# A change to a kernel

A Trainium2 kernel in raw Bass. Each change is traced through the code before it is run; then its result is given, and at the end why.

## The inputs

From the reference program:

~~~python
D_MODEL = 1024
BATCH = 1
SEQ = 512
DEPTH = 1
D_MIX = D_MODEL
HEAD_DIM = 64
GDN_HEADS = (D_MIX // 2) // HEAD_DIM
GDN_WIDTH = GDN_HEADS * HEAD_DIM
CONV_K = 4
CHUNK = 64
SWA_Q_HEADS = (D_MIX // 2) // HEAD_DIM
SWA_KV_HEADS = 2
SWA_GROUP = SWA_Q_HEADS // SWA_KV_HEADS
SWA_Q_WIDTH = SWA_Q_HEADS * HEAD_DIM
SWA_KV_WIDTH = SWA_KV_HEADS * HEAD_DIM
WINDOW = 128
BLOCK = 128
ROPE_THETA = 10000.0
N_GROUPS = 4
EXPERTS_PER_GROUP = 8
N_EXPERTS = N_GROUPS * EXPERTS_PER_GROUP
TOP_K = 2
D_EXPERT = D_MODEL // 4
EPS = 1e-6
IN_WIDTHS = (GDN_WIDTH, GDN_WIDTH, GDN_WIDTH, GDN_WIDTH, GDN_HEADS, GDN_HEADS,
             SWA_Q_WIDTH, SWA_KV_WIDTH, SWA_KV_WIDTH)
IN_WIDTH = sum(IN_WIDTHS)
MIX_OUT_WIDTH = GDN_WIDTH + SWA_Q_WIDTH
HEAD_DIM_2 = 128
HEADS_PER_GROUP = 4
DILATED_GROUPS = ((128, 1), (512, 4), (2048, 16))
N_GROUPS_2 = 3
N_ATTN_HEADS = N_GROUPS_2 * HEADS_PER_GROUP
ATTN_QKV_WIDTH = N_ATTN_HEADS * HEAD_DIM_2
BAND_BLOCK = 128
LRU_WIDTH = D_MODEL
def setup_inputs(seed=0):
    out = dict(first_inputs(seed))
    for name, value in second_inputs(seed + 1).items():
        if name != "x":
            out[name + "_2"] = value
    return out
def setup_inputs(seed=0):
    import zlib
    import numpy as np
    out = dict(_drawn_inputs(seed))
    spreads = {}
    factors = {'q_norm': 5.17,
     'k_norm': 5.405,
     'sinks': 63.76,
     'b_group': 22.529,
     'b_router': 7.832,
     'lru_b_x_2': 8.0,
     'lru_b_a_2': 8.0,
     'ffn2_norm_post_2': 3.785}
    for name, (base, spread) in spreads.items():
        noise = np.random.default_rng([zlib.crc32(name.encode()), seed]).standard_normal(out[name].shape)
        drawn = base * np.exp(spread * noise) if base else spread * noise
        out[name] = __import__('jax').numpy.asarray(drawn.astype(out[name].dtype))
    for name, factor in factors.items():
        out[name] = (out[name] * factor).astype(out[name].dtype)
    return out
~~~

## The kernel

This version passes the check below. Parts that the changes do not touch are left out, as marked.

~~~python
from contextlib import ExitStack
import numpy as np
import concourse.bass as bass
from concourse import mybir
F32 = mybir.dt.float32
F32R = mybir.dt.float32r
I32 = mybir.dt.int32
U32 = mybir.dt.uint32
BF16 = mybir.dt.bfloat16
ALU = mybir.AluOpType
ACT = mybir.ActivationFunctionType
AX_X = mybir.AxisListType.X
P = 128
T = 512
D = 1024
NT = T // P
KD = D // P
HD = 64
H = 8
NPAIR = H // 2
CHUNK = 64
WINW = 2832
QKV = 1536
N_EXP, N_GRP, EPG, F_EXP = 32, 4, 8, 256
CAP = P
# ... lines 26 to 61 left out
    half = HD // 2
# ... lines 63 to 77 left out
    at, where = 0, {}
# ... lines 79 to 91 left out
POSITION_CONSTANTS, WHERE = constants()
def build(nc, a, const_dram, out):
    ctx = ExitStack()
    with ctx:
        memory = ctx.enter_context(ExitStack())
        def sb(name, shape, dt=F32):
# ... lines 98 to 102 left out
        SUCCESSOR = {
# ... lines 104 to 110 left out
            "l_abs": ("g_abs", 1), "l_exp": ("g_exp", 1), "l_c": ("g_ss", 1), "l_scan": ("g_X", 10 * c),
            "l_conv": ("g_Xs", 10 * c), "m_attn": ("g_w", v), "l_gate_ps": ("g_nw", v), "l_gates": ("g_v", v),
            "l_tanh": ("g_vnew", v), "last_low": ("g_out", v), "l_sqrt": ("g_o_taken", v), "m_attn_ps": ("g_osq", NT),
# ... lines 114 to 126 stand in the diff
            "wo_high": ("h_high", 80 + KD), "wo_low": ("h_low", 16 + KD), "o_turned": ("wab_loaded", 16),
            "o_high": ("qkv_taken", 12), "o_low": ("g_scaled", 1), "p1_low_dve": ("brow_stored", 48), "out1_half": ("p1_low_dve", 52),
            "x1_new": ("rows_loaded", 128),
            "g_parts": ("brow_ps", 1), "g_normed": ("brow_ready", 1), "skv_taken": ("const_loaded", 16),
            "g_beta": ("vectors2_loaded", 128), "g_Tt": ("silu_done", 12), "g_Tm": ("qkv_turned", 12), "ada_turned": ("conv_done", 12), "ffn2_high": ("ffn1_high", 33), "ffn2_low": ("ffn1_low", 33),
            "ffn1_raw0": ("ada_loaded0", 16), "ffn1_raw1": ("ada_loaded1", 16), "ffn1_raw2": ("ada_loaded2", 16),
            "ffn2_raw0": ("ada_loaded3", 16), "ffn2_raw1": ("ada_loaded4", 16), "ffn2_raw2": ("ada_loaded5", 16),
            "out_stored": ("ada_loaded6", 16), "tables_loaded": ("ada_loaded7", 16), "g_exps": ("ada1_ps", 1),
# ... lines 135 to 137 left out
        def S(name):
            if name in SUCCESSOR:
                return S(SUCCESSOR[name][0])
            if name not in sems:
                sems[name] = ctx.enter_context(nc.semaphore(name))
            return sems[name]
        tally = {}
        def nxt(e, name, by=1):
            key = (str(e.engine), name)
            tally[key] = tally.get(key, before(name)) + by
            e.wait_ge(S(name), tally[key])
# ... lines 149 to 154 left out
        def con(name):
            at, n = WHERE[name]
            return K[:, at:at + n]
        ident, ones, eps = con("ident"), con("ones"), con("eps")
# ... lines 159 to 162 left out
        cols1 = sb("cols1", [P, 120])
# ... lines 164 to 177 left out
        for name, shape in tensors[:-1] + [("hid_high", [P, HID]), ("hid_low", [P, HID]), ("between", [P, HI_AT - 2 * HID]),
                                           ("hT_high", [P, KD * T])]:
            split[name] = typed.enter_context(nc.sbuf_tensor(name + "_split", shape, F32R))
        typed.close()
        for name, shape in tensors[:-1] + [("low_end", [P, 8192]), ("expert_out", [P, 8192]), ("small_end", [P, 2616]),
                                           ("places", [P, 4096]), ("h2_low", [P, 4096])]:
            view = ctx.enter_context(nc.sbuf_tensor(name + "_moe", shape, F32R))
            split.setdefault(name, view)
        bank = [ctx.enter_context(nc.psum_tensor(f"bank{i}", [P, 512], F32)) for i in range(8)]
        def region(at, width, pattern=None, base=None, **kw):
            r = (A if base is None else base)[:, at:at + width]
            return r.rearrange(pattern, **kw) if pattern else r
        hflat = hT[:, :, :].rearrange("p k t -> p (k t)")
        ROWS = {}
        at = 0
# ... lines 193 to 196 left out
        def row(name):
            at, n = ROWS[name]
            return rows[:, at:at + n]
        SLOTS = []
        FIRST = {}
# ... lines 202 to 241 left out
        def load(sp, first, count):
            for i in range(first, first + count):
                if i >= RING:
# ... lines 245 to 247 left out
                    sp.wait_ge(S("slots_used"), free)
                src = SLOTS[i]
                n = src.shape[-1]
                view = ring[:, i % RING, 0:src.shape[1] * n].rearrange("p (k n) -> p k n", n=n)
                sp.dma_start(view, src).then_inc(loaded[i % RING], 16)
# ... lines 253 to 256 left out
        VEC1 = [("b_ada", 48), ("norm_mix", 8), ("norm_ffn", 8), ("c", 8), ("conv_w", 48)]
# ... lines 258 to 264 left out
        def col(c, table):
            at = 0
            for name, n in table:
                if name == c:
                    return at, n
                at += n
# ... lines 271 to 286 left out
        def act_small(act):
            at, _ = WHERE["bucket0"]
# ... lines 289 to 294 left out
        def act_rows(act):
            for name, (at, n) in ROWS.items():
                src = a[name][0:1, :].broadcast_to([P, n])
                act.dma_start(rows[:, at:at + n], src).then_inc(S("rows_loaded"), 16)
            act.dma_start(wab, w_in[:, 2048:2064].rearrange("(k p) n -> p k n", p=P)).then_inc(S("wab_loaded"), 16)
        def pe_small(pe):
            nxt(pe, "ident_loaded", 16)
            nxt(pe, "vectors_loaded", 16 * len(VEC1))
            pe.transpose(bank[0][:, 0:120], vec1[0:120, :], ident[0:120, 0:120]).then_inc(S("vectors_turned"), 1)
            nxt(pe, "vectors2_loaded", 16 * len(VEC2))
            pe.transpose(bank[1][:, 0:88], vec2[0:88, :], ident[0:88, 0:88]).then_inc(S("vectors_turned"), 1)
        def dve_small(dve):
            nxt(dve, "vectors_turned")
            dve.tensor_copy(cols1[:, :], bank[0][:, 0:120]).then_inc(S("columns_ready"), 1)
            nxt(dve, "vectors_turned")
            dve.tensor_copy(cols2[:, :], bank[1][:, 0:88])
        def act_c(act):
            nxt(act, "columns_ready")
            at, n = col("c", VEC1)
            act.activation(cact[:, :], cols1[:, at:at + n], ACT.Silu).then_inc(S("cact_ready"), 1)
        ada_w = region(6144, 16384, "p (i k n) -> p i k n", i=8, n=256)
        ada_acc = region(22528, 2048, "p (i n) -> p i n", i=8)
# ... lines 317 to 334 left out
        def dve_ada1(dve, slots):
            for i in slots:
# ... lines 337 to 344 left out
                mm.then_inc(S("ada_sums"), 1)
# ... lines 346 to 363 left out
        def act_ada2(act, u):
            if u % 2 == 0:
                nxt(act, "ada_ps")
                act.activation(ada_row[0:1, :], bank[7][0:1, 0:256], ACT.Copy).then_inc(S("ada_taken"), 1)
        def pe_ada2_turn(pe, u):
# ... lines 369 to 378 left out
            if u % 2 == 1:
                mm.then_inc(S("slots_used"), 2)
            if u == 15:
                pe.drain().then_inc(S("ada_turned"), 1)
        def dve_ada2_part(dve, u):
# ... lines 384 to 386 left out
            acc = ada_sum[:, i % 2, :]
            if u % 2 == 0:
                dve.wait_ge(loaded[s % RING], 16 * (s // RING + 1))
                if i >= 2:
                    dve.wait_ge(S("slots_used"), FIRST["ada2"] + 2 * i - 2)
# ... lines 392 to 395 left out
            if u % 2 == 1:
                mm.then_inc(S("ada_acc"), 1)
# ... lines 398 to 406 left out
        def act_hT(act, scale, shift):
            nxt(act, "mod_ready")
            for k in range(KD):
                nxt(act, "x_turned")
                if k % 2 == 0:
                    act.activation(hT[:, k, :], bank[k][:, :], ACT.Identity, bias=shift[:, k:k + 1],
                                   scale=scale[:, k:k + 1])
                    act.drain()
                    act.activation(h_hi[:, k, :], hT[:, k, :], ACT.Copy).then_inc(S("h_high"), 1)
                else:
                    act.activation(h_hi[:, k, :], bank[k][:, :], ACT.Identity, bias=shift[:, k:k + 1],
                                   scale=scale[:, k:k + 1]).then_inc(S("h_high"), 1)
# ... lines 419 to 441 left out
        def pe_turn1_last(pe):
            nxt(pe, "mod_ready")
            for t in range(NT):
                mm = pe.transpose(bank[KD - 1][:, t * P:(t + 1) * P], xn1[:, t, (KD - 1) * P:KD * P], ident)
# ... lines 446 to 449 left out
        convT = region(0, QKV // P * T, "p (m t) -> p m t", t=T)
        qkv = region(6144, NT * QKV, "p (t n) -> p t n", n=QKV)
        kbG = region(12288, 2048, "p (t n) -> p t n", n=512)
        z = region(14336, 2048, "p (t n) -> p t n", n=512)
        mixed = region(16384, 4096, "p (t n) -> p t n", n=D)
# ... lines 455 to 464 stand in the diff
        P1_HI = [region(6144, 2048, base=split["hid_high"]), region(8192, 2048, base=split["hid_high"]),
                 region(12288 - HID, 2048, base=split["hid_low"]), region(14336 - HID, 2048, base=split["hid_low"])]
        skv_hi = region(0, 2176, "p (k n) -> p k n", base=split["hid_high"], n=272)
        ab_lo = region(2176, 128, "p (k n) -> p k n", base=split["hid_high"], n=16)
        SKV, Z = FIRST["skv"], FIRST["z"]
        def p1_hi(s, n):
            if s == SKV:
                return skv_hi[:, :, 0:256]
            if s >= Z:
# ... lines 474 to 479 left out
        def act_p1(act, s):
            n = SLOTS[s].shape[-1]
            act.wait_ge(loaded[s % RING], 16 * (s // RING + 1))
            if s >= Z:
                act.wait_ge(S("slots_used"), P1[7 + s - Z] + 1)
            elif s - 1 >= 4:
                old = s - 4 if s - 5 >= SKV else s - 5
                act.wait_ge(S("slots_used"), old + 1)
            if s == SKV:
                nxt(act, "wab_loaded", 16)
                act.activation(skv_hi[:, :, 256:272], wab, ACT.Copy)
            act.activation(p1_hi(s, n), slot_view(s, n), ACT.Copy).then_inc(S("p1_high"), 1)
        def p1_low(e, s, done):
            n = SLOTS[s].shape[-1]
            e.wait_ge(S("p1_high"), s + 1 + before("p1_high"))
            w = slot_view(s, n)
            parts = 1 if done == "p1_low_dve" else 4
            k = w.shape[1] // parts
            for q in range(parts):
                c = slice(q * k, q * k + k)
                i = e.tensor_tensor(p1_lo(s, n)[:, c, :], w[:, c, :], p1_hi(s, n)[:, c, :].bitcast(F32), ALU.subtract)
            if s == SKV:
                i = e.tensor_tensor(ab_lo, wab, skv_hi[:, :, 256:272].bitcast(F32), ALU.subtract)
            i.then_inc(S(done), 1)
        def need_low(pe, s):
            nxt(pe, "p1_low_dve" if s < SKV or s >= Z else "p1_low_pool")
        def pe_gemm_n(pe, s, banks, first=False):
            for half in range(2):
# ... lines 508 to 519 left out
                mm.then_inc(S("slots_used"), 1)
        def tokens(k, t):
            return hT[:, k, t * P:(t + 1) * P]
        def pe_proj1(pe):
# ... lines 524 to 534 left out
            mm.then_inc(S("slots_used"), 1)
            for i in range(NM // 2):
                s = FIRST["qkv"] + i
# ... lines 538 to 555 stand in the diff
            for s in range(SKV, SKV + 3):
                act_p1(act, s)
            nxt(act, "proj1_done")
            act.activation(g_beta, b_in, ACT.Sigmoid).then_inc(S("g_beta"), 1)
# ... lines 560 to 611 stand in the diff
            i.then_inc(S("sq_taken"), 1)
            dve_angles(dve)
            dve.wait_ge(S("slots_used"), FIRST["skv"] + 1)
            for t in range(NT):
                i = dve.tensor_copy(ab[:, t, :], bank[2 + t][:, 256:272])
            i.then_inc(S("proj1_done"), 1)
            for t in range(NT):
                i = dve.tensor_copy(skv[:, t, :], bank[2 + t][:, 0:256])
            i.then_inc(S("skv_taken"), 1)
            for m in range(NM):
                dve_conv1(dve, m)
                if m == 0:
# ... lines 624 to 663 stand in the diff
            r = small[:, at:at + width]
            return r.rearrange(pattern, **kw) if pattern else r
        pos_i = sm(0, NT).bitcast(I32)
        pos_f = sm(4, NT)
        cos = region(26960, 128, "p (t f) -> p t f", t=NT)
# ... lines 669 to 674 stand in the diff
        sq4 = sq.rearrange("p t (h e) -> p t h e", e=HD)
        sk3 = skv[:, :, 0:128]
# ... lines 677 to 681 left out
        q_T = region(0, 2048, "p (j t) -> p j t", base=hflat, t=T)
        k_T = region(2048, 1024, "p (g t) -> p g t", base=hflat, t=T)
        Pw = region(23616, 1024, "p (b i k) -> p b i k", b=2, i=2)
# ... lines 685 to 694 left out
        def dve_swa_sums(dve):
            nxt(dve, "w_squares")
            dve.tensor_reduce(w_ss[:, :, 0:H], squares_q.rearrange("p t (h e) -> p t h e", e=HD), AX_X, ALU.add)
            dve.tensor_reduce(w_ss[:, :, H:NW], squares_k.rearrange("p t (h e) -> p t h e", e=HD), AX_X, ALU.add)\
               .then_inc(S("w_ss"), 1)
        def dve_angles(dve):
# ... lines 701 to 707 left out
            dve.tensor_scalar(turns, ang, 1.0 / TWO_PI, ROUND, ALU.mult, ALU.add)
            dve.drain()
            dve.tensor_scalar(turns, turns, ROUND, None, ALU.subtract)
            for c in (C1, C2, C3):
                dve.drain()
                dve.scalar_tensor_tensor(ang, turns, -c, ang, ALU.mult, ALU.add)
            dve.drain()
            dve.tensor_scalar(ang, ang, NEAR_PI, -NEAR_PI, ALU.min, ALU.max)
            dve.drain()
# ... lines 717 to 753 stand in the diff
                    dve.tensor_tensor(x2, u[2], u[3], ALU.add)
                else:
                    for i in range(2):
                        dve.tensor_tensor(kk[:, t, :, i, 0:half], u[0], u[1], ALU.subtract)
# ... lines 758 to 783 stand in the diff
            return (n - 1, 2 * P) if n else (0, P)
        def pe_swa(pe):
            def scores(u):
                n, j = UNITS[u]
# ... lines 788 to 793 stand in the diff
                                   k_T[r, j // 2, n0 * P:n0 * P + w], start=True, stop=True)
                mm.then_inc(S("w_scores"), 1)
            def turn(u):
                n, j = UNITS[u]
                nxt(pe, "w_p")
                for i in range(2):
                    for b in range(span(n)[1] // P):
                        mm = pe.transpose(bank[4 + u % 2][:, (2 * i + b) * P:(2 * i + b + 1) * P],
                                          Pw[:, u % 2, i, b * P:(b + 1) * P], ident)
                mm.then_inc(S("w_p_turned"), 1)
            def values(u):
                n, j = UNITS[u]
# ... lines 806 to 809 left out
                for i in range(2):
                    h = 2 * j + i
                    for b in range(w // P):
                        mm = pe.matmul(bank[6][:, h * HD:(h + 1) * HD], PwT[:, u % 2, i, b * P:(b + 1) * P],
# ... lines 814 to 825 stand in the diff
                    values(u - 1)
            values(len(UNITS) - 1)
            pe_ada2_turn(pe, 15)
        def dve_swa(dve):
            mask = con("window")
            for u, (n, j) in enumerate(UNITS):
                _, w = span(n)
                c = slice(2 * u, 2 * u + 2)
                nxt(dve, "w_scores")
# ... lines 835 to 842 stand in the diff
                dve.drain()
# ... lines 844 to 852 stand in the diff
            c = slice(8 * n, 8 * n + 8)
            dve.wait_ge(S("w_values"), 4 * (n + 1))
            dve.wait_ge(S("w_p"), 4 * (n + 1))
            dve.tensor_tensor(w_den[:, c], w_den[:, c], w_es[:, c], ALU.add)
            dve.drain()
            dve.reciprocal(w_es[:, c], w_den[:, c])
            dve.drain()
            dve.tensor_tensor(mixed[:, n, 512:1024].rearrange("p (h e) -> p h e", e=HD),
                              bank[6][:, :].rearrange("p (h e) -> p h e", e=HD),
                              w_es[:, c].unsqueeze(2).broadcast_to([P, H, HD]), ALU.mult)\
               .then_inc(S("w_o_taken"), 1)
# ... lines 864 to 891 left out
        g_u, g_e, g_s, g_z, g_q, g_g, g_beta, g_G, g_expG, g_kdec, g_ea = (th(216 + 32 * i) for i in range(11))
        g_dec = sm(568, 32, "p (t c j) -> p t c j", t=NT, c=2)
        g_ss = sm(600, 64, "p (t h) -> p t h", t=NT)
# ... lines 895 to 898 left out
        qg = region(0, 2048, "p (t n) -> p t n", t=NT)
        kb = region(2048, 2048, "p (t n) -> p t n", t=NT)
        kdec = region(4096, 2048, "p (t n) -> p t n", t=NT)
        qn, kn, vb = (qkv[:, :, 512 * i:512 * i + 512] for i in range(3))
# ... lines 903 to 933 left out
        def dve_gdn_abs(dve):
# ... lines 935 to 937 left out
            dve.scalar_tensor_tensor(g_s, g_u, -1.0, g_u, ALU.mult, ALU.max).then_inc(S("g_abs"), 1)
        def dve_gdn_gate(dve):
# ... lines 940 to 943 left out
            dve.scalar_tensor_tensor(g_g, g_s, -1.0, g_ea, ALU.mult, ALU.mult).then_inc(S("g_ready"), 1)
        def scaled(e, dst, src, by):
            for t in range(NT):
                i = e.tensor_tensor(dst[:, t, :].rearrange("p (h e) -> p h e", e=HD),
                                    src[:, t, :].rearrange("p (h e) -> p h e", e=HD),
                                    by[:, t, :].unsqueeze(2).broadcast_to([P, H, HD]), ALU.mult)
            return i
        def dve_gdn_prep(dve):
            nxt(dve, "g_sums")
            dve.tensor_copy(g_G, bank[6][:, 0:32].rearrange("p (t h) -> p t h", t=NT))
            dve.drain()
            dve.tensor_tensor(g_kdec, bank[6][:, 32:64].rearrange("p (t h) -> p t h", t=NT), g_G, ALU.subtract)\
               .then_inc(S("g_G"), 1)
            nxt(dve, "g_squares")
            dve.tensor_reduce(g_ss, squares.rearrange("p t (h e) -> p t h e", e=HD), AX_X, ALU.add)\
               .then_inc(S("g_ss"), 1)
            nxt(dve, "g_roots")
            dve.reciprocal(g_ss, g_r)
# ... lines 962 to 972 stand in the diff
            nxt(pool, "qkv_taken", 3 * NT)
            scaled(pool, vb, vb, g_beta)
            nxt(pool, "g_normed")
            nxt(pool, "g_exps")
            scaled(pool, kdec, kn, g_kdec)
# ... lines 978 to 983 stand in the diff
        def act_gdn_prep(act):
            act.drain()
            act.activation(squares, qkv[:, :, 0:1024], ACT.Square).then_inc(S("g_squares"), 1)
            nxt(act, "g_G")
            act.activation(g_expG, g_G, ACT.Exp)
            act.activation(g_kdec, g_kdec, ACT.Exp)
            for c in range(2):
                for i in range(2):
                    r = slice(64 * i, 64 * i + 64)
                    src = bank[6][r, 64 + 32 * c:96 + 32 * c].rearrange("p (t j i) -> p t j i", t=NT, i=2)
                    act.activation(g_dec[r, :, c, :], src[:, :, :, i], ACT.Exp)
            act.drain().then_inc(S("g_exps"), 1)
            nxt(act, "g_ss")
            act.activation(g_r, g_ss, ACT.Sqrt, bias=eps).then_inc(S("g_roots"), 1)
        def pe_gdn_sums(pe):
# ... lines 999 to 1002 left out
            mm.then_inc(S("g_sums"), 1)
# ... lines 1004 to 1052 left out
        def pe_values_gdn(pe, t, c):
            rc = slice(64 * c, 64 * c + 64)
            if c == 0:
                pe.wait_ge(S("g_T_odd"), ODD_AT[t, "qg"])
# ... lines 1057 to 1111 left out
        def act_wo(act, i):
            act.wait_ge(loaded[wo_at(i)], 16 * ((FIRST["w_out"] + i) // RING + 1))
# ... lines 1114 to 1162 left out
        def pe_w_out(pe):
# ... lines 1164 to 1171 left out
            for t in range(NT):
                for half in range(2):
# ... lines 1174 to 1179 left out
                    else:
                        mm.then_inc(S("slots_used"), 4)
# ... lines 1182 to 1221 left out
        def act_o_root(act, t0, t1):
            act.wait_ge(S("g_oss"), t1)
            act.activation(g_or[:, t0:t1, :], g_os[:, t0:t1, :], ACT.Sqrt, bias=eps, scale=1.0 / HD)
            act.drain().then_inc(S("g_oroot"), 1)
        def act_end_step(act, s):
# ... lines 1227 to 1230 left out
            if 24 <= s < 24 + NT:
                act.activation(z[:, s - 24, :], z[:, s - 24, :], ACT.Silu).then_inc(S("z_silu"), 1)
            if s == LAST + 1:
                for k in range(4):
                    nxt(act, "swa_turned")
                    act.activation(swaT_hi[:, k, :], bank[SWA_BANKS[k]][:, :], ACT.Copy).then_inc(S("swa_high"), 1)
# ... lines 1237 to 1293 left out
        def pe_gdn(pe):
            for s in range(N_STEP):
# ... lines 1296 to 1306 left out
                for u in units(s, TURN, X1):
# ... lines 1308 to 1317 left out
                    if p == GROW:
# ... lines 1319 to 1324 left out
                        pe.wait_ge(S("g_U"), u + 1)
# ... lines 1326 to 1541 left out
        def act_h2T(act, t, scale, shift):
            nxt(act, "x_turned")
            for k in range(4):
                i = act.activation(hT[:, k, t * P:(t + 1) * P], bank[2 * t][:, k * P:(k + 1) * P], ACT.Identity,
                                   bias=shift[:, k:k + 1], scale=scale[:, k:k + 1])
# ... lines 1547 to 1560 left out
        SLOTS_ = 2 * T
        xn2 = region(6144, 2048, "p (b n) -> p b n", b=2)
        h2_high = region(0, 4096, "p (t n) -> p t n", base=split["low_end"], t=NT)
        h2_low = region(0, 4096, "p (t n) -> p t n", base=split["h2_low"], t=NT)
        h2tok = region(8192, 4096, "p (t n) -> p t n", t=NT)
        iota_wide = region(12288, SLOTS_)
# ... lines 1567 to 1579 left out
        def mr(at, width, pattern=None, **kw):
# ... lines 1581 to 1608 left out
        w_row = mr(0, SLOTS_ + CAP)
# ... lines 1610 to 1787 left out
            dve.tensor_tensor(r_wl, r_w, r_wh.bitcast(F32), ALU.subtract).then_inc(S("w_split"), 1)
# ... lines 1789 to 2144 left out
        def three(pe, dst, left, right, start, stop):
            for n, (l, r) in enumerate(((0, 0), (0, 1), (1, 0))):
                mm = pe.matmul(dst, left[l], right[r], start=start and n == 0, stop=stop and n == 2)
            return mm
# ... lines 2149 to 2205 left out
        def pe_xT(pe, t, at=ALL_BANKS):
# ... lines 2207 to 2255 left out
        def act_rows_in(act, post_name, pre_name, after=None):
# ... lines 2257 to 2261 left out
        def turned_of(t, half, at=(0, 2, 4, 6)):
# ... lines 2263 to 2283 left out
        def act_xT(act, t, at=ALL_BANKS):
# ... lines 2285 to 2333 left out
        def dve_xT(dve, t, at=ALL_BANKS):
# ... lines 2335 to 2364 left out
        tables = [region(20608, 1024, "p (h k) -> p h k", h=4), region(21632, 512, "p (h k) -> p h k", h=4),
# ... lines 2366 to 2370 left out
        brow_dram = [nc.dram_tensor(f"bias_rows{g}", (4, BIAS[g][1]), F32, kind="Internal").ap() for g in range(3)]
# ... lines 2372 to 2395 left out
        def act_tables(act):
            for g, (w, n) in enumerate(BIAS):
                src = bass.AP(brow_dram[g].tensor, 0, [[1, P], [n, 4], [1, w]])
# ... lines 2399 to 2407 left out
        MIX = FIRST["q0"]
# ... lines 2409 to 2412 left out
        def sp_mix(sp):
            for n in range(N_MIX):
                sp.wait_ge(S("slots_used"), MIX + n - 2)
                src = SLOTS[MIX + n]
# ... lines 2417 to 2669 left out
        def dve_mix(dve):
# ... lines 2671 to 2688 left out
            for n in range(REC_W, OUT2):
# ... lines 2690 to 2695 left out
                dve.drain().then_inc(S("m_merged"), 1)
# ... lines 2697 to 2736 left out
        def dve_combine(dve):
# ... lines 2738 to 2746 left out
            dve.drain().then_inc(S("c_diff"), 1)
# ... lines 2748 to 2768 left out
            dve.drain().then_inc(S("attn_ready"), 1)
        def act_combine(act):
# ... lines 2771 to 2773 left out
            act.drain().then_inc(S("c_exp"), 1)
# ... lines 2775 to 2779 left out
        def pe_combine(pe):
# ... lines 2781 to 2784 left out
            mm.then_inc(S("attn_turned"), 1)
# ... lines 2786 to 2792 left out
        merged_hi.append(region(10240, T, base=split["hid_high"]))
# ... lines 2794 to 2803 left out
        def col2(name, i):
            at, _ = col(name, VEC2)
            return cols2[:, at + i:at + i + 1]
        A_BANKS = (6, 7, 2, 3, 4, 5)
        def pe_lru(pe):
# ... lines 2809 to 2811 left out
            for m in range(KD):
# ... lines 2813 to 2815 left out
                for which in range(2):
# ... lines 2817 to 2820 left out
                    if which == 0 and m == KD - 1:
                        mm.then_inc(S("slots_used"), 1)
                if m < KD - 1:
                    mm.then_inc(S("l_gate_ps"), 1)
                else:
                    mm.then_inc(S("slots_used"), 1)
        def pe_attn(pe):
            for i in range(4):
                w = mix_raw(pe, ATTN + i)
                for j in range(2):
# ... lines 2831 to 2840 left out
                    else:
                        mm.then_inc(S("slots_used"), 1)
        def act_lru(act):
            nxt(act, "l_c")
            for m in range(KD):
# ... lines 2846 to 2848 left out
                else:
                    act.wait_ge(S("slots_used"), MIX + LRU + 2)
# ... lines 2851 to 2856 left out
            for m in range(KD):
                act.activation(l_t[:, m, :], l_t[:, m, :], ACT.Tanh, scale=l_c[:, m:m + 1]).then_inc(S("l_tanh"), 1)
# ... lines 2859 to 2862 left out
        def act_coefficients(act):
            nxt(act, "l_abs")
            act.activation(l_e, l_z, ACT.Exp, scale=-1.0).then_inc(S("l_exp"), 1)
        def dve_coefficients(dve):
            at, _ = col("lru_a_param_2", VEC2)
# ... lines 2868 to 2878 left out
        def dve_attn(dve, ms):
            for m in ms:
                if m % 2 == 0:
                    nxt(dve, "m_attn_ps")
                else:
                    dve.wait_ge(S("slots_used"), MIX + ATTN + m // 2 + 1)
# ... lines 2885 to 2915 left out
        def pe_out2(pe):
# ... lines 2917 to 2932 left out
            for i in range(2):
# ... lines 2934 to 2938 left out
                mm.then_inc(S("slots_used"), 1)
            w = [down(i) for i in (2, 3)]
            for t in range(NT):
                for half in range(2):
# ... lines 2943 to 2947 left out
                    else:
                        mm.then_inc(S("slots_used"), 2)
# ... lines 2950 to 2961 left out
        def _(sp):
# ... lines 2963 to 2979 left out
        def _(act):
# ... lines 2981 to 2987 left out
            nxt(act, "rows_loaded", 16 * len(ROWS))
            act.wait_ge(S("x_turned"), 1)
            act.wait_ge(S("ada_sums"), 2)
            for s in (0, 1):
# ... lines 2992 to 2999 stand in the diff
            act_gdn(act)
            act_router_weights(act)
# ... lines 3002 to 3018 left out
            act_rows_in(act, "ffn2_norm_post_2", None, FIRST["ffn2"] + 2 * NPAIRS)
            act_last(act, FIRST["ffn2_down"] + NPAIRS)
        @block.tensor
        def _(pe):
# ... lines 3023 to 3025 left out
            pe_turn1(pe)
            pe_ada1(pe, 1, 7)
# ... lines 3028 to 3035 stand in the diff
            nxt(pe, "g_scaled")
# ... lines 3037 to 3056 left out
        def _(dve):
# ... lines 3058 to 3087 left out
            dve_between(dve, 1.0)
            dve_ffn(dve, "ffn2")
# ... lines 3090 to 3096 stand in the diff
            pool_route(pool)
            pool_ffn(pool, "ffn1")
# ... lines 3099 to 3115 left out
~~~

## The check

Each version is built for the chip and then run in the instruction-level simulator with its race detector on. The run must end, and the outputs must be finite and agree with the reference within bounds. A version can fail by a data race, a semaphore race, a deadlock, NaN or inf, wrong values, a read of memory that it has not written, or a refusal by the build. The simulator fills memory that was never written with NaN and refuses most reads of bytes that still belong to an earlier tile.

## Change 1, to the kernel above

~~~diff
--- before.py
+++ after.py
@@ -114,13 +114,13 @@
             "ffn1_free": ("g_Ml", 10 * c), "ffn1_gu": ("g_T", 12 * c),
             "ffn1_sg": ("g_Y", 10 * c), "ffn2_free": ("g_state", v - 1), "ffn2_gu": ("g_kk", v), "ffn2_sg": ("g_kq", v),
             "f_squares": ("w_ss", 1), "f_ss": ("w_roots", 1), "f_root": ("angles", 1), "post_loaded": ("rotation", 1),
-            "c_diff": ("g_U", v), "c_exp": ("g_Grow", v), "attn_ready": ("g_oroot", 2), "attn_turned": ("w_turned", 1),
+            "c_diff": ("g_U", v), "c_exp": ("g_Grow", v), "attn_ready": ("g_oroot", 2), "attn_turned": ("w_turned", 1 + NPAIR),
             "attnT_ready": ("w_kT", 1), "rec_ready": ("w_qk", 1),
             "m_sigmoids": ("g_roots", 1), "l_mixed": ("g_diff", v), "l_rec": ("g_decay", v),
             "rec_high": ("w_squares", 1),
             "rest_low": ("btab_ones", 1),
-            "rest_raw1": ("sq_taken", 1), "rest_raw2": ("proj1_done", 1), "m_merged": ("g_G", 1), "ada_taken": ("conv_in", 12), "ada_acc": ("vectors_turned", 2), "w_recip": ("columns_ready", 1), "w_normed": ("cact_ready", 1),
-            "h2_low": ("g_squares", 1), "w_split": ("g_ready", 1), "w_row_ps": ("g_sums", 1), "w_row": ("w_qT", 1), "iota_wide": ("ada_sums", 5),
+            "rest_raw1": ("sq_taken", 1), "rest_raw2": ("proj1_done", 1), "m_merged": ("g_G", 1), "ada_taken": ("conv_in", 12), "ada_acc": ("vectors_turned", 2),
+            "h2_low": ("g_squares", 1), "w_split": ("g_ready", 1), "w_row_ps": ("g_sums", 1), "w_row": ("w_qT", NPAIR), "iota_wide": ("ada_sums", 5),
             "p1_high": ("x_loaded", 64), "tile_done": ("p1_high", 75), "m_high": ("r_wexp", 1), "m_low": ("r_taken", 1), "xT_high": ("g_MT", 8), "hT_low": ("g_X1", 8),
             "p1_low_pool": ("buckets_loaded", 32), "swa_turned": ("p1_low_pool", 39), "swa_high": ("qkvT_ps", 6), "swa_low": ("positions_loaded", 16),
             "h_high": ("vectors_loaded", 80), "h_low": ("ident_loaded", 16),
@@ -455,10 +455,11 @@
         ab = region(20480, 64, "p (t n) -> p t n", n=16)
         sq = region(20544, 2048, "p (t n) -> p t n", n=512)
         skv = region(22592, 1024, "p (t n) -> p t n", n=256)
-        convin = region(23616, 1040, "p (b t) -> p b t", b=2)
         xn1 = region(24656, 4096, "p (t n) -> p t n", n=D)
         junk1 = region(1024, D)
-        convacc = region(24656, 1024, "p (b t) -> p b t", b=2)
+        convacc = region(23616, 2048, "p (b t) -> p b t", b=4)
+        CONV_BANKS = (6, 7, 0, 1)
+        V_BANKS = (7, 0, 1, 6)
         NM = QKV // P
         h_hi = region(16384 - HID, 4096, "p (k t) -> p k t", base=split["hid_low"], t=T)
         h_lo = split["hT"]
@@ -538,18 +539,26 @@
                 need_low(pe, s)
                 w = (p1_hi(s, 256), p1_lo(s, 256))
                 for j in range(2):
-                    if i > 0:
-                        nxt(pe, "conv_in")
+                    m = 2 * i + j
+                    if m >= 4:
+                        nxt(pe, "conv_done")
                     for k in range(KD):
-                        mm = three(pe, bank[j][:, :], [x[:, k, j * P:(j + 1) * P] for x in w],
+                        mm = three(pe, bank[CONV_BANKS[m % 4]][:, :], [x[:, k, j * P:(j + 1) * P] for x in w],
                                    (h_hi[:, k, :], h_lo[:, k, :]), k == 0, k == KD - 1)
                     if j == 0:
                         mm.then_inc(S("qkvT_ps"), 1)
-                mm.then_inc(S("slots_used"), 1)
+                    else:
+                        mm.then_inc(S("slots_used"), 1)
+                    if m == 8:
+                        nxt(pe, "skv_taken")
+                        pe_qkv(pe, 0, (2, 3, 4, 5))
+                    if m == 10:
+                        nxt(pe, "qkv_taken", NT)
+                        pe_qkv(pe, 1, (2, 3, 4, 5))
+            nxt(pe, "conv_done")
             pe_gdn_sums(pe)
-            nxt(pe, "conv_in", 2)
         def pe_z(pe):
-            nxt(pe, "skv_taken")
+            nxt(pe, "qkv_taken", NT)
             pe_gemm_n(pe, FIRST["z"], bank[2:6])
         def act_proj1(act):
             act.activation(g_ea, row("a_log").unsqueeze(1).broadcast_to([P, NT, H]), ACT.Exp)
@@ -560,52 +569,56 @@
             nxt(act, "skv_taken")
             act.activation(squares_q, sq, ACT.Square)
             act.activation(squares_k, sk3, ACT.Square).then_inc(S("w_squares"), 1)
+            at, _ = col("conv_w", VEC1)
             for m in range(NM):
                 i, j = m // 2, m % 2
                 if j == 0:
                     nxt(act, "qkvT_ps")
                 else:
                     act.wait_ge(S("slots_used"), FIRST["qkv"] + i + 1)
-                if m >= 2:
-                    nxt(act, "conv_done")
-                act.activation(convin[:, j, 3:3 + T], bank[j][:, :], ACT.Copy).then_inc(S("conv_in"), 1)
+                if m >= 4:
+                    nxt(act, "silu_done")
+                act.activation(convacc[:, m % 4, :], bank[CONV_BANKS[m % 4]][:, :], ACT.Identity, bias=con("zero"),
+                               scale=cols1[:, at + 36 + m:at + 37 + m]).then_inc(S("conv_in"), 1)
                 if j == 0 and i < 4:
                     act_p1(act, FIRST["qkv"] + i + 2)
+                if m == NM - 3:
+                    act_p1(act, Z)
                 if m == NM - 1:
-                    act_p1(act, Z)
                     act_p1(act, Z + 1)
                 if m >= 2:
-                    act.activation(convT[:, m - 2, :], convacc[:, j, :], ACT.Silu).then_inc(S("silu_done"), 1)
+                    act_silu(act, m - 2)
                 if m == 2:
+                    nxt(act, "g_abs")
+                    act.activation(g_e, g_s, ACT.Exp, scale=-1.0).then_inc(S("g_exp"), 1)
+                if m == 3:
                     nxt(act, "w_ss")
                     act.activation(w_r, w_ss, ACT.Sqrt, bias=eps, scale=1.0 / HD).then_inc(S("w_roots"), 1)
-                if m == 3:
+                if m == 4:
                     nxt(act, "angles")
                     act.activation(sin, ang, ACT.Sin)
                     act.activation(cos, turns, ACT.Sin).then_inc(S("rotation"), 1)
-                if m == 4:
-                    nxt(act, "g_abs")
-                    act.activation(g_e, g_s, ACT.Exp, scale=-1.0).then_inc(S("g_exp"), 1)
+                if m == 8:
+                    act_qkv(act, 0, (2, 3, 4, 5))
+                if m == 10:
+                    act_qkv(act, 1, (2, 3, 4, 5))
             for m in (NM - 2, NM - 1):
-                nxt(act, "conv_done")
-                act.activation(convT[:, m, :], convacc[:, m % 2, :], ACT.Silu).then_inc(S("silu_done"), 1)
+                act_silu(act, m)
+        def act_silu(act, m):
+            nxt(act, "conv_done")
+            act.activation(convT[:, m, :], convacc[:, m % 4, :], ACT.Silu).then_inc(S("silu_done"), 1)
         def dve_conv1(dve, m):
             at, _ = col("conv_w", VEC1)
-            j = m % 2
+            acc, src = convacc[:, m % 4, :], bank[CONV_BANKS[m % 4]]
             nxt(dve, "conv_in")
-            if m >= 2:
-                nxt(dve, "silu_done")
-            dve.drain()
-            dve.tensor_scalar(convacc[:, j, :], convin[:, j, 3:3 + T], cols1[:, at + 36 + m:at + 37 + m],
-                              None, ALU.mult)
             for tap in range(3):
-                dve.drain()
+                d = 3 - tap
                 w = cols1[:, at + 12 * tap + m:at + 12 * tap + m + 1]
-                i = dve.scalar_tensor_tensor(convacc[:, j, :], convin[:, j, tap:tap + T], w,
-                                             convacc[:, j, :], ALU.mult, ALU.add)
+                i = dve.scalar_tensor_tensor(acc[:, d:T], src[:, 0:T - d], w, acc[:, d:T], ALU.mult, ALU.add)
+                if tap < 2:
+                    dve.drain()
             i.then_inc(S("conv_done"), 1)
         def dve_proj1(dve):
-            dve.memset(convin[:, :, 0:3], 0.0)
             dve.wait_ge(S("slots_used"), FIRST["sq"] + 2)
             for t in range(NT):
                 i = dve.tensor_copy(sq[:, t, :], bank[t][:, :])
@@ -624,40 +637,35 @@
                     dve_swa_sums(dve)
                 if m == 1:
                     dve_gdn_abs(dve)
-                if m == 2:
-                    nxt(dve, "w_roots")
-                    dve.reciprocal(w_ss, w_r).then_inc(S("w_recip"), 1)
-                if m == 5:
+                if m == 3:
                     dve_gdn_gate(dve)
-                if m == 8:
-                    nxt(dve, "w_normed")
-                    nxt(dve, "rotation")
-                if 8 <= m < 8 + NT:
-                    dve_rope(dve, m - 8)
-            dve.drain().then_inc(S("w_qk"), 1)
-            for s in (Z, Z + 1):
-                p1_low(dve, s, "p1_low_dve")
+                if m == 4:
+                    dve_swa_prep(dve)
+                if 6 <= m < 9:
+                    dve_rope(dve, m - 6)
+                if m == 9:
+                    p1_low(dve, Z, "p1_low_dve")
+                if m == 10:
+                    dve_rope(dve, NT - 1)
+                    dve.drain().then_inc(S("w_qk"), 1)
+            p1_low(dve, Z + 1, "p1_low_dve")
         def dve_z(dve):
             dve.wait_ge(S("slots_used"), FIRST["z"] + 2)
             for t in range(NT):
                 i = dve.tensor_copy(z[:, t, :], bank[2 + t][:, :])
             i.then_inc(S("z_taken"), 1)
-        def pe_qkv(pe):
-            nxt(pe, "silu_done", NM)
-            for t in range(NT):
-                for g in range(3):
-                    b = bank[(3 * t + g) % 2]
-                    if 3 * t + g >= 2:
-                        nxt(pe, "qkv_taken")
-                    for m in range(4):
-                        mm = pe.transpose(b[:, m * P:(m + 1) * P], convT[:, 4 * g + m, t * P:(t + 1) * P], ident)
-                    mm.then_inc(S("qkv_turned"), 1)
-        def act_qkv(act):
-            for t in range(NT):
-                for g in range(3):
-                    nxt(act, "qkv_turned")
-                    act.activation(qkv[:, t, 512 * g:512 * g + 512], bank[(3 * t + g) % 2][:, :], ACT.Copy)\
-                       .then_inc(S("qkv_taken"), 1)
+        def pe_qkv(pe, g, banks):
+            nxt(pe, "silu_done", 4)
+            for t in range(NT):
+                for m in range(4):
+                    mm = pe.transpose(bank[banks[t]][:, m * P:(m + 1) * P], convT[:, 4 * g + m, t * P:(t + 1) * P],
+                                      ident)
+                mm.then_inc(S("qkv_turned"), 1)
+        def act_qkv(act, g, banks):
+            for t in range(NT):
+                nxt(act, "qkv_turned")
+                act.activation(qkv[:, t, 512 * g:512 * g + 512], bank[banks[t]][:, :], ACT.Copy)\
+                   .then_inc(S("qkv_taken"), 1)
         small = region(28880, 1216)
         NW = H + 2
         def sm(at, width, pattern=None, **kw):
@@ -669,6 +677,8 @@
         sin = region(27088, 128, "p (t f) -> p t f", t=NT)
         ang = region(27216, 128, "p (t f) -> p t f", t=NT)
         turns = region(27344, 128, "p (t f) -> p t f", t=NT)
+        rope_c1, rope_s2 = (region(26704 + 128 * i, 128, "p (t f) -> p t f", t=NT) for i in range(2))
+        rope_s1, rope_c2 = ang, turns
         w_ss = sm(8, 40, "p (t h) -> p t h", t=NT)
         w_r = sm(48, 40, "p (t h) -> p t h", t=NT)
         w_mx, w_nmx, w_den, w_es = (sm(88 + 32 * i, 32) for i in range(4))
@@ -717,37 +727,39 @@
             dve.scalar_tensor_tensor(turns, ang, -1.0, ang, ALU.mult, ALU.min)
             dve.drain()
             dve.tensor_scalar(turns, turns, float(np.pi / 2), None, ALU.add).then_inc(S("angles"), 1)
-        def pool_swa_prep(pool):
-            for s in range(SKV, FIRST["qkv"] + 4):
+        def pool_p1(pool):
+            for s in range(SKV, Z):
                 p1_low(pool, s, "p1_low_pool")
-            nxt(pool, "w_recip")
-            for t in range(NT):
-                k4 = sk3[:, t, :].rearrange("p (h e) -> p h e", e=HD)
-                pool.tensor_tensor(sq4[:, t], sq4[:, t], w_ss[:, t, 0:H].unsqueeze(2).broadcast_to([P, H, HD]), ALU.mult)
-                pool.tensor_tensor(k4, k4, w_ss[:, t, H:NW].unsqueeze(2).broadcast_to([P, 2, HD]), ALU.mult)
-            p1_low(pool, FIRST["qkv"] + 4, "p1_low_pool")
-            nxt(pool, "rows_loaded", 16 * len(ROWS))
-            pool.drain()
-            for t in range(NT):
-                k4 = sk3[:, t, :].rearrange("p (h e) -> p h e", e=HD)
-                pool.tensor_tensor(sq4[:, t], sq4[:, t], row("q_norm").unsqueeze(1).broadcast_to([P, H, HD]), ALU.mult)
-                i = pool.tensor_tensor(k4, k4, row("k_norm").unsqueeze(1).broadcast_to([P, 2, HD]), ALU.mult)
-            i.then_inc(S("w_normed"), 1)
-            p1_low(pool, FIRST["qkv"] + 5, "p1_low_pool")
+        def dve_swa_prep(dve):
+            nxt(dve, "w_roots")
+            dve.reciprocal(w_ss, w_r)
+            nxt(dve, "rotation")
+            half = HD // 2
+            shape = [P, NT, half]
+            norm = row("q_norm")
+            for x, c, n in ((rope_c1, cos, 0), (rope_s2, sin, half), (rope_s1, sin, 0), (rope_c2, cos, half)):
+                dve.tensor_tensor(x, c, norm[:, n:n + half].unsqueeze(1).broadcast_to(shape), ALU.mult)
+            dve.drain()
+            dve.tensor_scalar(w_ss[:, :, 0:H], w_ss[:, :, 0:H], HD ** -0.5, None, ALU.mult)
+            for t in range(NT):
+                for g in range(2):
+                    k = sk3[:, t, HD * g:HD * g + HD]
+                    dve.scalar_tensor_tensor(k, k, w_ss[:, t, H + g:H + g + 1], row("k_norm"), ALU.mult, ALU.mult)
+            dve.drain()
         def dve_rope(dve, t):
             half = HD // 2
             for heads, src in ((H, sq4[:, t]), (2, sk3[:, t, :].rearrange("p (h e) -> p h e", e=HD))):
                 shape = [P, heads, half]
-                c = cos[:, t, :].unsqueeze(1).broadcast_to(shape)
-                s = sin[:, t, :].unsqueeze(1).broadcast_to(shape)
+                tables = (rope_c1, rope_s2, rope_s1, rope_c2) if heads == H else (cos, sin, sin, cos)
+                c1_, s2_, s1_, c2_ = (x[:, t, :].unsqueeze(1).broadcast_to(shape) for x in tables)
                 x1, x2 = src[:, :, 0:half], src[:, :, half:HD]
                 base = 27472 if heads == H else 28496
                 u = [region(base + heads * half * i, heads * half, "p (h f) -> p h f", f=half) for i in range(4)]
                 dve.drain()
-                dve.tensor_tensor(u[0], x1, c, ALU.mult)
-                dve.tensor_tensor(u[1], x2, s, ALU.mult)
-                dve.tensor_tensor(u[2], x1, s, ALU.mult)
-                dve.tensor_tensor(u[3], x2, c, ALU.mult)
+                dve.tensor_tensor(u[0], x1, c1_, ALU.mult)
+                dve.tensor_tensor(u[1], x2, s2_, ALU.mult)
+                dve.tensor_tensor(u[2], x1, s1_, ALU.mult)
+                dve.tensor_tensor(u[3], x2, c2_, ALU.mult)
                 dve.drain()
                 if heads == H:
                     dve.tensor_tensor(x1, u[0], u[1], ALU.subtract)
@@ -758,26 +770,30 @@
                         dve.tensor_tensor(kk[:, t, :, i, half:HD], u[2], u[3], ALU.add)
                 if t >= 1:
                     dve.drain()
+        Q_BANKS = (4, 5, 7, 0)
         def pe_swa_turn(pe):
             nxt(pe, "w_qk")
             nxt(pe, "z_taken")
-            for j in range(NPAIR):
-                for t in range(NT):
-                    pe.transpose(bank[j][:, t * P:(t + 1) * P], sq[:, t, j * P:(j + 1) * P], ident)
             for g in range(2):
                 for t in range(NT):
-                    mm = pe.transpose(bank[4 + g][:, t * P:(t + 1) * P],
+                    mm = pe.transpose(bank[2 + g][:, t * P:(t + 1) * P],
                                       kk[:, t, g].rearrange("p i e -> p (i e)"), ident)
             mm.then_inc(S("w_turned"), 1)
+            for j in range(NPAIR):
+                if j >= 2:
+                    nxt(pe, "qkv_taken")
+                for t in range(NT):
+                    mm = pe.transpose(bank[Q_BANKS[j]][:, t * P:(t + 1) * P], sq[:, t, j * P:(j + 1) * P], ident)
+                mm.then_inc(S("w_turned"), 1)
         def dve_swa_turn(dve):
             nxt(dve, "w_turned")
             for j in range(NPAIR):
-                dve.tensor_copy(q_T[:, j, :], bank[j][:, :])
-            dve.drain().then_inc(S("w_qT"), 1)
+                nxt(dve, "w_turned")
+                dve.tensor_copy(q_T[:, j, :], bank[Q_BANKS[j]][:, :]).then_inc(S("w_qT"), 1)
         def act_swa_turn(act):
             nxt(act, "w_turned")
             for g in range(2):
-                act.activation(k_T[:, g, :], bank[4 + g][:, :], ACT.Copy)
+                act.activation(k_T[:, g, :], bank[2 + g][:, :], ACT.Copy)
             act.drain().then_inc(S("w_kT"), 1)
         UNITS = [(n, j) for n in range(NT) for j in range(NPAIR)]
         def span(n):
@@ -788,6 +804,8 @@
                 n0, w = span(n)
                 if u >= 2:
                     nxt(pe, "w_s_taken")
+                if u < NPAIR:
+                    nxt(pe, "w_qT")
                 for i in range(2):
                     r = slice(64 * i, 64 * i + 64)
                     mm = pe.matmul(bank[2 * (u % 2) + i][:, 0:w], q_T[r, j, n * P:(n + 1) * P],
@@ -814,12 +832,13 @@
                                        skv[:, n0 + b, 128 + HD * (h // 4):128 + HD * (h // 4) + HD],
                                        start=(b == 0), stop=(b == w // P - 1))
                 mm.then_inc(S("w_values"), 1)
-            nxt(pe, "w_qT")
             nxt(pe, "w_kT")
+            nxt(pe, "qkv_taken", 2)
             scores(0)
+            scores(1)
             for u in range(len(UNITS)):
-                if u + 1 < len(UNITS):
-                    scores(u + 1)
+                if u + 2 < len(UNITS):
+                    scores(u + 2)
                 turn(u)
                 pe_ada2(pe, u)
                 if u:
@@ -835,8 +854,8 @@
                 if u >= 2:
                     nxt(dve, "w_p_turned")
                 for i in range(2):
-                    s = dve.scalar_tensor_tensor(Pw[:, u % 2, i, 0:w], bank[2 * (u % 2) + i][:, 0:w], HD ** -0.5,
-                                                 mask[:, 2 * P - w:2 * P], ALU.mult, ALU.add)
+                    s = dve.scalar_tensor_tensor(Pw[:, u % 2, i, 0:w], bank[2 * (u % 2) + i][:, 0:w],
+                                                 w_ss[:, n, 2 * j + i:2 * j + i + 1], mask[:, 2 * P - w:2 * P], ALU.mult, ALU.add)
                 s.then_inc(S("w_s_taken"), 1)
                 dve.drain()
                 dve.tensor_reduce(w_mx[:, c], Pw[:, u % 2, :, 0:w], AX_X, ALU.max)
@@ -844,9 +863,9 @@
                 dve.tensor_tensor(w_mx[:, c], w_mx[:, c], row("sinks")[:, 2 * j:2 * j + 2], ALU.max)
                 dve.drain()
                 dve.tensor_scalar(w_nmx[:, c], w_mx[:, c], -1.0, None, ALU.mult).then_inc(S("w_max"), 1)
+                if n >= 1 and j == 1:
+                    outputs(dve, n - 1)
                 dve_ada2_part(dve, u)
-                if u >= 1 and u % NPAIR == 0:
-                    outputs(dve, n - 1)
             outputs(dve, NT - 1)
             dve_ada2(dve)
         def outputs(dve, n):
@@ -962,11 +981,8 @@
             dve.drain()
             dve.tensor_scalar(g_ss[:, :, 0:H], g_ss[:, :, 0:H], HD ** -0.5, None, ALU.mult)
             dve.drain()
-            scaled(dve, kn, kn, g_ss[:, :, H:2 * H]).then_inc(S("g_normed"), 1)
-            scaled(dve, qn, qn, g_ss[:, :, 0:H])
-            dve.drain()
-            nxt(dve, "g_exps")
-            scaled(dve, qg, qn, g_expG)
+            scaled(dve, kn, kn, g_ss[:, :, H:2 * H])
+            scaled(dve, qn, qn, g_ss[:, :, 0:H]).then_inc(S("g_normed"), 1)
             dve.drain().then_inc(S("g_scaled"), 1)
         def pool_gdn_prep(pool):
             nxt(pool, "g_beta")
@@ -978,6 +994,7 @@
             scaled(pool, kb, kn, g_beta)
             pool.drain()
             scaled(pool, kbG, kb, g_expG)
+            scaled(pool, qg, qn, g_expG)
             pool.memset(state, 0.0)
             pool.memset(vnew, 0.0)
             pool.drain().then_inc(S("g_parts"), 1)
@@ -2992,8 +3009,8 @@
                 act_p1(act, s)
             act_hT(act, c1(8), c1(0))
             act_proj1(act)
-            act_qkv(act)
             act_gdn_prep(act)
+            act_qkv(act, 2, V_BANKS)
             act_swa_turn(act)
             act_swa(act)
             meet(act)
@@ -3028,8 +3045,9 @@
             pe_turn1_last(pe)
             nxt(pe, "const_loaded", 16)
             pe_proj1(pe)
-            pe_qkv(pe)
             pe_z(pe)
+            nxt(pe, "g_exps")
+            pe_qkv(pe, 2, V_BANKS)
             pe_swa_turn(pe)
             pe_swa(pe)
             meet(pe)
@@ -3090,7 +3108,7 @@
             dve_last(dve, 0.5)
         @block.gpsimd
         def _(pool):
-            pool_swa_prep(pool)
+            pool_p1(pool)
             pool_gdn_prep(pool)
             meet(pool)
             pool_gdn(pool)
~~~

### Trace

1. Hunks in order.
- SUCCESSOR: `w_turned` base becomes 1+NPAIR and `w_qT` becomes NPAIR; `w_recip` and `w_normed` go.
- Regions: `convin` goes; `convacc` is 23616..25664, four buffers; `CONV_BANKS=(6,7,0,1)`, `V_BANKS=(7,0,1,6)`.
- `pe_proj1`: rotates the four banks, with `pe_qkv` 0 and 1 inside; new waits on `conv_done`, `skv_taken`, `qkv_taken`.
- `act_proj1`: scales straight from PSUM; `act_silu`, `act_qkv` 0 and 1 and `act_p1(Z)` move.
- `dve_conv1`: reads PSUM directly. `dve_proj1`: new order.
- `pe_qkv`/`act_qkv`: per group, four banks.
- Rope tables at 26704..26960 and over `ang`/`turns`. Pool normalisation becomes `dve_swa_prep`.
- `Q_BANKS=(4,5,7,0)`, k in banks 2 and 3; `w_turned` and `w_qT` counted per pair; two scores issued ahead; q scale applied at the scores; `outputs` moves.
- `qg` moves to Pool; V turned after `g_exps`.

2. Successor counts. PE increments `w_turned` once for k and once per j: 5 = 1+NPAIR. DVE increments `w_qT` 4 times = NPAIR. `conv_in`, `conv_done`, `silu_done`, `qkv_turned`, `qkv_taken` still total 12 each. `p1_low_pool` runs over SKV..Z-1, 7 slots, matching 39-32. Counts agree.

3. Convolution algebra. The old tap read input t+tap-3. The new one, with d=3-tap, does `acc[:, d:T] += w*src[:, 0:T-d]`, so acc[t] gains w*x[t-d]. The full-length term is the ACT scale with `cols1[at+36+m]`. Drains separate the taps; the last tap carries `conv_done`. Each STT has one PSUM tensor input, which the Trainium skill's PSUM page permits for VectorE. `con("zero")` depends on a constant table that is left out.

4. Conv bank rotation. m=0..3 use banks 6,7,0,1. At m=4 PE waits `conv_done` 1, at m=11 it waits 8 (m=7, bank 1). DVE reads bank m only after `conv_in`, so the ACT read is over. After the loop the wait is 9, so m=8 (bank 6) is read before `pe_gdn_sums` writes bank 6. `convacc` m=4 waits `silu_done` 1, itself after `conv_done` 1. These accesses are ordered.

5. Can the interleaving deadlock? PE after m=8 needs silu 4, i.e. `act_silu(3)` at ACT m=5: issued. After m=10 PE needs silu 8, i.e. `act_silu(7)` at ACT m=9, which follows `act_p1(Z)`. That call waits `P1[7]+1`; the list P1 is left out. If P1[7] is slot 7, the slots_used wait is 8, already met at m=9; slots 7 and 8 own buffers 12288 and 14336, clear of `qkv`'s 6144..12288. The printed lines show no cycle. DVE at m=4 waits `w_roots` (ACT m=3) and `rotation` (ACT m=4); ACT m=4 has silu 2 before it, needing only `conv_done` 3. No cycle.

6. Does `act_qkv(0)` at ACT m=8 overwrite live P1_HI? It writes 6144..6656, 7680..8192 and so on, within buffers 0 and 1 and up to 11264. Those buffers served qkv slots i=2 and i=3, m=4..7. ACT has waited for PE's m=8, issued after them, and the skill's TensorE page says matmuls complete in order. Closed.

7. Moved `w_ss` wait: silu 1 now precedes it. Silu 1 needs `conv_done` 2, and DVE runs `dve_swa_sums` before conv 1, so the sums are finished. The placement of the squares does not matter here.

8. `dve_swa_prep`. The `rows_loaded` wait on Pool is gone, but ACT waits `16 * len(ROWS)` at its start and DVE waits ACT's `w_roots`. Tables: c1=cos*n1, s2=sin*n2, s1=sin*n1, c2=cos*n2; u0-u1 = x1n1c-x2n2s and u2+u3 = x1n1s+x2n2c, correct. `ang` and `turns` are overwritten only after `rotation`. The q scale `w_ss[:, n, 2j+i]` is per q token, which is the score partition; it includes HD^-0.5. Correct values.

9. V group. Banks 7,0,1 are free because `silu_done` 12 implies `conv_done` 12; bank 6 is free after `g_exps`. `act_gdn_prep` writes `squares` before convT 8..11 is turned; where `squares` lies is left out. `qg` (0..2048) is written by Pool after `qkv_taken` 12, so convT 0..3 is dead.

10. SWA turn banks. PE's `qkv_taken` tallies run 4 (m=10), 8 (`pe_z`), 9 (j=2, bank 7), 10 (j=3, bank 0), then 12 in `pe_swa`. Banks 2..5 are covered by `z_taken`. The transposes are safe on entry.

11. What frees these banks for the scores? `scores(0)` writes `bank[2 * (u % 2) + i][:, 0:w]`, banks 0 and 1, w=128. Its waits are `w_kT`, `qkv_taken` 12 and, in `if u < NPAIR: nxt(pe, "w_qT")`, `w_qT` at base+1. Base+1 means DVE has copied j=0, from bank 4. Bank 0 holds q for j=3: `Q_BANKS[3]` is 0, read by `dve.tensor_copy(q_T[:, 3, :], bank[0][:, :])`, whose increment is the fourth.

12. Does another wait cover it? `w_kT` is ACT after copying banks 2 and 3. `qkv_taken` 12 is ACT after banks 7,0,1,6. `w_s_taken` is waited only at u>=2. The old kernel waited for `w_qT` once after a drain behind all copies; now each unit with u < NPAIR takes one. `scores(1)` waits base+2 and writes banks 2,3, safe through `w_kT`. So nothing orders PE's write of bank 0 in `scores(0)` with DVE's j=3 read.

13. By timing, PE signals `w_turned` 5 at the end of the j=3 transposes and can go straight on to `scores(0)`. DVE can only start the j=3 copy after that same signal. The write and the read are in the same bank and the same quadrants, columns 0..127 overlapping. The skill's PSUM page names such a pair a collision and asks for semaphores by bank × quadrant.

14. Remaining: `turn(0)` uses bank 4 after `w_p`, behind DVE's copies in DVE order. `outputs` at j==1 waits `w_values` 4n first; PE has issued those without needing unit u's later work, and the bank 6 handover lines are partly left out.

15. Weighing: the unordered bank 0 pair (PE `scores(0)` against DVE's `q_T[:, 3]` copy) follows from printed lines on every schedule. P1's values, `squares`' place and the `zero` constant are unseen and only possible faults. The forecast is that the race detector reports a PSUM data race on bank 0.

Verdict before the run: it fails with a data race (chance of passing: 6 in 100).

### Result

The version failed with a data race.

~~~text
PsumBankConflict: PSUM bank conflict (core 0): DVE READ(bank0) and the earlier PE WRITE(bank0) both use PSUM bank 0, partitions 0-31, and nothing orders them: the earlier instruction is PE instruction #780 and engine DVE is only synchronized with PE instructions through #779.
Prior Instruction I-3199 :  PE Matmult wait:S[w_qT]>=1 out=[dt.float32@bank0_set:[[512, 128], [1, 128]]] in=[dt.float32@hT_set+2048:[[4096, 64], [1, 128]], dt.float32@hT_set:[[4096, 64], [1, 128]]] start_tensor_calc=True stop_tensor_calc=True tile_size=(64, 128) tile_position=(0, 0) 
Current Instruction I-11478 : DVE TensorCopy wait:S[w_turned]>=5 out=[dt.float32@hT_set+1536:[[4096, 128], [1, 512]]] in=[dt.float32@bank0_set:[[512, 128], [1, 512]]]  update:S[w_qT]++1
~~~

## Trying a fix

Steps 11 to 13 found it: the DVE TensorCopy waiting `w_turned`>=5 is the j=3 copy from `Q_BANKS[3]`; the PE Matmult waiting `w_qT`>=1 is `scores(0)`, instruction 780. Bank 6 avoids the scores; moving V's second tile there makes `qkv_taken` 10 release it.

~~~diff
--- before.py
+++ after.py
@@ -460,5 +460,5 @@
         convacc = region(23616, 2048, "p (b t) -> p b t", b=4)
         CONV_BANKS = (6, 7, 0, 1)
-        V_BANKS = (7, 0, 1, 6)
+        V_BANKS = (7, 6, 0, 1)
         NM = QKV // P
         h_hi = region(16384 - HID, 4096, "p (k t) -> p k t", base=split["hid_low"], t=T)
@@ -771,5 +771,5 @@
                 if t >= 1:
                     dve.drain()
-        Q_BANKS = (4, 5, 7, 0)
+        Q_BANKS = (4, 5, 7, 6)
         def pe_swa_turn(pe):
             nxt(pe, "w_qk")
~~~

Scores use banks 0 to 3, now disjoint from all q banks; `qkv_taken` 12 still frees 0 and 1. Bank 6 is free for V after `g_exps`, and `values(0)` writes it only after `turn(0)` has waited for `w_p`, behind DVE's q copies. No count changes. The remaining risk is a fault hidden behind this one, in the unseen placement of `squares` or the left-out waits. Chance of passing: 83 in 100.

The patched version passed the check.

The run confirms that the two bank choices close the PE and DVE conflict and that no other fault showed; the patched version was not run on a chip. It cures the fault by separating banks: no wait or count changes, and the waits for `w_qT` per pair stay. That `w_p` comes after DVE's copies of q rests on left-out lines, those of `act_swa` and of DVE's block, so the pass settles that order for the simulator only.

## Why change 1 failed

The rule, from the message and the Trainium skill's PSUM page, is that a bank × quadrant shared by two engines must be ordered. The outcome on a chip would depend on timing: by that page a collision error and wrong reads if the two accesses overlap, and by the printed lines q lost for the first token tile if the write lands before the copy. The earlier kernel also used bank 0 for q, but its single `w_qT` came after a drain behind all four copies.

The trace in hindsight. Steps 11 to 13 decided it. The counts hold when recounted: `w_turned` 5, `w_qT` 4, and PE's `qkv_taken` waits at 4, 8, 9, 10 and 12. Step 5 rests on the left-out list P1, step 6 on a reading of which slots used the buffers, and steps 3 and 9 leave `con("zero")` and the place of `squares` open. The patched version keeps all of these lines, so its pass settles those doubts for the simulator only. The trace named no second definite fault.

To carry over. When one semaphore that covered several copies is split into an increment per copy, check what each early consumer writes, by bank × quadrant in PSUM, against the sources of the copies it no longer waits for, as well as the data it reads.
